# A change to a kernel

A Trainium2 kernel in raw Bass. Each change is traced through the code before it is run; then its result is given, and at the end why.

## The inputs

From the reference program:

~~~python
D_MODEL = 2048
BATCH = 1
SEQ = 512
DEPTH = 1
P_DIM = 256
CONV_CH = 1024
CONV_WIDTH = 31
ATTN_HEADS = 8
ATTN_HEAD_DIM = 64
ATTN_V_DIM = 2 * ATTN_HEAD_DIM
Q_BLOCK = 128
N_BRANCHES = 2
PEER_HEADS = 8
PEER_N_KEYS = 128
PEER_N_EXPERTS = PEER_N_KEYS * PEER_N_KEYS
PEER_KEY_DIM = 256
PEER_HALF = PEER_KEY_DIM // 2
PEER_TOPK = 16
TOKEN_BLOCK = 128
LN_EPS = 1e-5
ALPHA = (2.0 * DEPTH) ** 0.25
BETA = (8.0 * DEPTH) ** -0.25
COL_CONV = 2 * CONV_CH
COL_Q = ATTN_HEADS * 2 * ATTN_HEAD_DIM
COL_K = ATTN_HEADS * 2 * ATTN_HEAD_DIM
COL_V = ATTN_HEADS * ATTN_V_DIM
COL_GATE = N_BRANCHES * D_MODEL
IN_COLS = COL_CONV + COL_Q + COL_K + COL_V + COL_GATE
SPLITS = (COL_CONV, COL_CONV + COL_Q, COL_CONV + COL_Q + COL_K, COL_CONV + COL_Q + COL_K + COL_V)
kernel_name = "hybrid_conv_diffattn_peer_deepnorm"
~~~

The reference program's inputs, by name, type and shape:

~~~text
x: float32 [1, 512, 2048]
p: float32 [1, 1, 512, 256]
w_in: float32 [1, 2048, 9216]
b_gate: float32 [1, 4096]
conv_dw_w: float32 [1, 31, 1, 1024]
conv_dw_b: float32 [1, 1024]
conv_ln_g: float32 [1, 1024]
conv_ln_b: float32 [1, 1024]
conv_w_out: float32 [1, 1024, 2048]
attn_lambda_q1: float32 [1, 64]
attn_lambda_k1: float32 [1, 64]
attn_lambda_q2: float32 [1, 64]
attn_lambda_k2: float32 [1, 64]
attn_subln_g: float32 [1, 128]
attn_w_o: float32 [1, 1024, 2048]
w_out: float32 [1, 2048, 2048]
ln1_g: float32 [1, 2048]
ln1_b: float32 [1, 2048]
peer_w_q: float32 [1, 2048, 2048]
peer_sub_keys: float32 [1, 8, 2, 128, 128]
peer_u: float32 [1, 16384, 2048]
peer_v: float32 [1, 16384, 2048]
ln2_g: float32 [1, 2048]
ln2_b: float32 [1, 2048]
ple_w_proj: float32 [1, 256, 2048]
ple_w_gate: float32 [1, 2048, 2048]
ple_b_gate: float32 [1, 2048]
~~~

## The kernel

This version passes the check below. Parts that the changes do not touch are left out, as marked.

~~~python
from contextlib import ExitStack
import concourse.bass as bass
from concourse import mybir
P = 128
F32 = mybir.dt.float32
F32R = mybir.dt.float32r
U32 = mybir.dt.uint32
ALU = mybir.AluOpType
ACT = mybir.ActivationFunctionType
AX = mybir.AxisListType
D = 2048
T = 512
TT = T // P
KD = D // P
CH = 1024
NH = 8
W = 31
NK = 128
TOPK = 16
PH = 8
ALPHA = 2.0 ** 0.25
LAM0 = 0.2
EPS = 1e-5
# ... lines 24 to 27 left out
U4 = 2 * PH
U5 = 128
U6 = 128
U7 = 2
# ... lines 32 to 37 left out
B5 = B4 + 2 * U4
B6 = B5 + 2 * U5
B7 = B6 + 2 * U6
B8 = B7 + 2 * U7
NB = B8 + 2 * U8
NU = NB // 2
AHEAD = 4
FIRST_GATE_TAIL = 3 * NH
TD = T - P
NX = 32
TU = TD - NX
NJ = P // NX
NP = PH * TOPK
NRT = 6
PRE = 10
POST = PRE + 8 * NRT
RING = 4
NXP = NP // NJ
NUP = NXP + NP
NTG = 24
TILE_DOTS = [j % 4 != 3 for j in range(32)]
POST_DOTS = [j % 5 != 4 and j < 20 for j in range(4 * (64 - POST))]
assert sum(TILE_DOTS) == NTG and NTG * NRT + sum(POST_DOTS) == NUP and NTG % RING == 0
assert NTG < NXP <= 2 * NTG
PUTS = 3 * NP
PUT_ROW = [6 + 154 * j // PUTS for j in range(PUTS)]
SUM_BLOCKS = 204
LEAD = 2
DVE_LO = B5 + 4 * PRE
C_BIAS, C_LNG, C_LNB, C_SLOPE, NCPAR = W, W + 1, W + 2, W + 3, W + 5
V_LN1G, V_LN1B, V_LN2G, V_LN2B, V_PLEB, V_BG, V_SUB = 0, 16, 32, 48, 64, 80, 112
NPV = 113
def build(nc, ws, xT, pT, cpar, pvec, lamT, keysT, u_tab, v_tab, out):
    out2 = out.rearrange("b t d -> (b t) d")
    gate_sp = nc.dram_tensor("gate_spill", (2 * KD, P, T), F32).ap()
    eg_sp = nc.dram_tensor("expert_spill", (NK, P, 2, TD), F32).ap()
    eg_flat = eg_sp.rearrange("k p c (t o) -> (k p c t) o", o=1)
    with ExitStack() as ctx:
        def sem(name):
            return ctx.enter_context(nc.semaphore(name))
        KB = 1024
        base = 16512
        size = 212832 - 64
        ctx.enter_context(nc.sbuf_tensor("arena", [P, size // 4], F32))
        def at(name, offset, shape, dt=F32):
            n = 4
            for s in shape[1:]:
                n *= s
            assert offset + n <= size, (name, offset + n, size)
            return nc.alloc_sbuf_tensor_at(name, shape, dt, offset=base + offset)
        o_raw, o_whi, o_wlo, o_ahi, o_alo, o_r, o_s, o_c = [
            k * KB for k in (0, 16, 32, 48, 80, 112, 144, 176)]
        raw = at("raw", o_raw, [P, 2, 2, 1024])
        whi = at("whi", o_whi, [P, 4, 1024], F32R)
        wlo = at("wlo", o_wlo, [P, 4, 1024], F32R)
        ahi = at("ahi", o_ahi, [P, KD, T], F32R)
        alo = at("alo", o_alo, [P, KD, T], F32R)
# ... lines 95 to 106 left out
        yacc = at("yacc", o_s + 24 * KB, [P, D])
        phi = at("phi", o_ahi + 24 * KB, [P, 2, T], F32R)
        plo = at("plo", o_ahi + 28 * KB, [P, 2, T], F32R)
        eT = at("eT", o_s, [P, KD, T])
        c = [o_c]
        def small(name, shape, dt=F32):
            n = 4
            for s in shape[1:]:
                n *= s
            t = at(name, c[0], shape, dt)
            c[0] += (n + 31) // 32 * 32
            return t
# ... lines 119 to 127 left out
        sub8 = small("sub8", [P, 1])
        eps = small("eps", [P, 1])
        gcol = small("gcol", [P, TD // P])
        o_phase = c[0]
# ... lines 132 to 151 left out
        zero = small("zero", [P, TD])
        assert c[0] <= size
        c[0] = o_s
        qT = small("qT", [P, T])
# ... lines 156 to 159 left out
        aT = small("aT", [P, 2, T])
        assert c[0] <= o_s + 16 * KB
        c[0] = o_phase
        sq = small("sq", [P, 2, T])
        std = small("std", [P, T])
        rstd = small("rstd", [P, T])
        nrm = small("nrm", [P, 2, T])
        assert c[0] <= o_after_ln
        c[0] = o_after_ln
        gl = small("gl", [P, 2, 2, T])
        mt = small("mt", [P, T])
        xr = small("xr", [P, 2, T])
        msum = small("msum", [P, T])
        assert c[0] <= size
        keys = at("keys", o_after_ln, [P, 2 * PH, NK])
        c[0] = o_phase
        s4 = small("s4", [P, TT, NK])
        s4b = small("s4b", [P, TT, NK])
        cand = small("cand", [P, TT, TOPK * TOPK])
        assert c[0] <= o_after_ln
        c[0] = o_after_ln + 8 * KB
        qs = small("qs", [P, 2, T])
        assert c[0] <= size
        c[0] = o_s
        top = small("top", [P, 2, TT, TOPK])
# ... lines 185 to 197 left out
        i1n = small("i1n", [P, TT, PH, TOPK])
        i2n = small("i2n", [P, TT, PH, TOPK])
        gn = small("gn", [P, TT, PH, TOPK])
        gsum = small("gsum", [P, TT * PH])
        grcp = small("grcp", [P, TT * PH])
        assert c[0] <= o_c
        c[0] = o_phase
        gd = small("gd", [P, NP])
        idf = small("idf", [P, NP])
        idx = small("idx", [P, NP], U32)
        hd = small("hd", [P, NP])
        xg = small("xg", [P, 2, NXP])
        hx = small("hx", [P, NXP])
        goff = small("goff", [P, TD // P, NP], U32)
        gval = small("gval", [P, TD // P, NP])
        o_route = c[0]
        gflat = small("gflat", [P, TD // P, NP])
        gone = small("gone", [P, TD // P, NP])
        same = small("same", [P, 2, NP])
        xsrc = small("xsrc", [P, 2, NP])
        c[0] = o_route
        hg = small("hg", [P, 2, 2, 2, TD])
        wt = small("wt", [P, TD])
        o_route_end = c[0]
        c[0] = max(c[0], o_after_ln + 8 * KB)
        hst = small("hst", [P, 2, TD])
        msum2 = at("msum2", c[0] - 3 * KB, [P, T])
        o_p = c[0]
        assert c[0] <= size
        c[0] = o_p
        pin = small("pin", [P, 2, T])
        assert c[0] <= size
        c[0] = o_after_ln
        sig = small("sig", [P, 2, T])
        yT = small("yT", [P, 2, T])
        yn = small("yn", [P, 2, TT, P])
        assert c[0] <= size
        ps = [ctx.enter_context(nc.psum_tensor(f"bank{i}", [P, T], F32)) for i in range(4)]
        quad = ctx.enter_context(nc.psum_tensor("quad", [P, D], F32))
        ps += [quad[:, i * T:(i + 1) * T] for i in range(4)]
        ps_s, ps_t, ps_x, ps_o = ps[2:4], ps[4:6], ps[6], ps[7]
        raw_in = [sem("raw_in0"), sem("raw_in1")]
        hi_done = sem("hi_done")
# ... lines 241 to 283 left out
        sum_ok = sem("sum_ok")
        put = [sem(f"put{a}") for a in range(TD // P)]
        evac5 = sem("evac5")
# ... lines 287 to 304 left out
        w_ok = sem("w_ok")
        evac6 = sem("evac6")
        p_in = sem("p_in")
        p_ok = sem("p_ok")
# ... lines 309 to 316 left out
        def _(sp):
            def load_unit(u, s):
                nxt = sp.snap(u + 2)
                sp.wait_ge(lo_done, 2 * u + 2)
                sp.dma_start(raw[:, s], ws[nxt]).then_inc(raw_in[s], 16)
# ... lines 322 to 338 left out
            def load_gates(j, s):
                j = sp.snap(j)
                sp.dma_start(gl[:, s, 0], gate_sp[j]).then_inc(gl_in[s], 16)
                sp.dma_start(gl[:, s, 1], gate_sp[j + KD]).then_inc(gl_in[s], 16)
# ... lines 343 to 355 left out
            def load_x(j, s):
                j = sp.snap(j)
                sp.dma_start(xr[:, s], xT[:, j]).then_inc(xr_in[s], 16)
# ... lines 359 to 370 left out
            def expert_loads(first, n):
                with sp.Fori(0, n) as i:
                    for s in range(2):
                        load_unit(2 * i + first + (B4 // 2 + s), s)
            def load_hg(k, s):
                k2 = sp.snap(k * 2)
                sp.dma_start(hg[:, s], eg_sp[bass.ds(k2, 2)].rearrange("k p c t -> p k c t")
                             ).then_inc(hg_in[s], 16)
            expert_loads(0, U4 // 2 + POST)
            for k in range(2 * (64 - POST)):
                load_unit(B5 // 2 + 2 * POST + k, k % 2)
                if k == 2:
                    sp.dma_start(pin[:], pT).then_inc(p_in, 16)
                if k == 6:
                    for a in range(TD // P):
                        sp.wait_ge(put[a], 16 * NP)
                    for s in range(2):
                        sp.wait_ge(gelu_out[s], 16 * 4)
                    for s in range(2):
                        load_hg(s, s)
                if k in (9, 10):
                    sp.wait_ge(w_ok, 2 * (k - 7) - 2)
                    load_hg(k - 7, k - 9)
            def group_loads(g, first=False, hg_pairs=4):
                for k in range(8):
                    if first and k in (0, 2):
                        for s in range(2):
                            sp.wait_ge(gelu_out[s], 16 * (6 if k == 0 else U5 // 2))
                    if first and k == 0:
                        for pair in range(2):
                            sp.wait_ge(w_ok, 6 + 2 * pair)
                            load_hg(4 + pair, pair)
                    load_unit(g * 8 + (B6 // 2 + k), k % 2)
                    if k % 2 == 1 and k // 2 < hg_pairs:
                        sp.wait_ge(w_ok, g * 8 + (8 + k + 1))
                        load_hg(sp.snap(g * 4 + (6 + k // 2)), k // 2 % 2)
            group_loads(0, first=True)
            with sp.Fori(1, 14) as g:
                group_loads(g)
            group_loads(14, hg_pairs=2)
            for k in range(8):
                load_unit(B6 // 2 + 15 * 8 + k, k % 2)
            with sp.Fori(0, (U7 + U8) // 2 - 1) as i:
                for s in range(2):
                    load_unit(2 * i + (B7 // 2 + s), s)
            for s in range(2):
                sp.wait_ge(out_done[s], 16 * KD // 2)
        @block.gpsimd
        def _(pool):
            nc.gpsimd.memset(ones[:], 1.0)
            nc.gpsimd.memset(eps[:], EPS)
            nc.gpsimd.memset(zero[:], 0.0)
            nc.gpsimd.iota(gcol[:], [[P, TD // P]], base=TD, channel_multiplier=1,
# ... lines 424 to 428 left out
            nc.gpsimd.iota(nd[:], [[1, T]], base=-(T - P), channel_multiplier=-1,
                           allow_small_or_imprecise_dtypes=True)
            pool.drain()
            nc.gpsimd.affine_select(out=ident[:], in_=ident[:], compare_op=ALU.not_equal, fill=1.0,
                                    base=0, pattern=[[-1, P]], channel_multiplier=1)
            nc.gpsimd.affine_select(out=nd[:], in_=nd[:], compare_op=ALU.is_ge, fill=-1e30,
                                    base=T - P, pattern=[[-1, T]], channel_multiplier=1)
            pool.drain().then_inc(const_ok, 1)
            def lo_part(b, s):
                pool.wait_ge(hi_done, b + 1)
                nc.gpsimd.tensor_tensor(wlo[:, s], raw[:, s // 2, s % 2], whi[:, s].bitcast(F32),
                                        ALU.subtract).then_inc(lo_done, 1)
            def lo_parts(first, n):
                with pool.Fori(0, n // 4) as i:
                    for s in range(4):
                        lo_part(4 * i + (first + s), s)
            def spread_picks():
                pool.wait_ge(xsrc_ok, 1)
                for j in range(NJ):
                    pool.dma_start(xg[j * NX:(j + 1) * NX], xsrc[P - NX:P, :, j * NXP:(j + 1) * NXP]
                                   ).then_inc(xg_in, 16)
            def put_gate(a, n):
                if n == 0:
                    pool.wait_ge(offs_ok, 1)
                    pool.wait_ge(zero_out, 16 * NK // 4)
                pool.wait_ge(sum_ok, (n // TOPK * 2 + a) * TOPK + n % TOPK + 1 if a < 2 else 2 * NP + n + 1)
                if n % TOPK == 0 and n:
                    pool.wait_ge(put[a], 16 * n)
                nc.gpsimd.indirect_dma_start(
                    eg_flat, bass.IndirectOffsetOnAxis(ap=goff[:, a, n:n + 1], axis=0),
                    gval[:, a, n:n + 1], None).then_inc(put[a], 16)
            def extra_gates():
                pool.wait_ge(hx_w, 1)
                for j in range(NJ):
                    pool.dma_start(gone[P - NX:P, TU // P, j * NXP:(j + 1) * NXP],
                                   hx[j * NX:(j + 1) * NX]).then_inc(xw_in, 16)
            def put_gates(n):
                if n == 3 * NTG + RING:
                    extra_gates()
                for j in range(PUTS):
                    if PUT_ROW[j] == n:
                        if j < 2 * NP:
                            put_gate(j // TOPK % 2, j // (2 * TOPK) * TOPK + j % TOPK)
                        else:
                            put_gate(TU // P, j - 2 * NP)
            def gather_u():
                for n in range(NUP):
                    if n >= RING:
                        pool.wait_ge(rows_used, n - RING + 1)
                    at_col = xg[:, 0, n:n + 1].bitcast(U32) if n < NXP else idx[:, n - NXP:n - NXP + 1]
                    nc.gpsimd.indirect_dma_start(
                        urows[:, n % RING], None, u_tab,
                        bass.IndirectOffsetOnAxis(ap=at_col, axis=0)).then_inc(rows_in[n % RING], 16)
                    put_gates(n)
            def gather_v():
                pool.wait_ge(blk_done, B6)
                for n in range(NP):
                    if n >= RING:
                        pool.wait_ge(rows_used, NUP + n - RING + 1)
                    nc.gpsimd.indirect_dma_start(
                        vrows[:, n % RING], None, v_tab,
                        bass.IndirectOffsetOnAxis(ap=idx[:, n:n + 1], axis=0)).then_inc(rows_in[n % RING], 16)
            lo_parts(0, DVE_LO)
            spread_picks()
            pool.wait_ge(offs_ok, 1)
            pool.wait_ge(xg_in, 16 * NJ)
            gather_u()
            gather_v()
            pool.wait_ge(lo_done, B7)
            lo_parts(B7, NB - B7)
        @block.tensor
        def _(pe):
            def three(ps_out, hi, lo, xh, xl, first, last):
                pe.matmul(ps_out, hi, xh, start=first, stop=False)
                pe.matmul(ps_out, hi, xl, start=False, stop=False)
                return pe.matmul(ps_out, lo, xh, start=False, stop=last)
            def one_block(b, s, bank, half, wait_x=None, n=T):
                pe.wait_ge(lo_done, b + 1)
                for k in range(8):
                    kk = 8 * half + k
                    if wait_x is not None:
                        pe.wait_ge(wait_x, kk + 1)
                    t = slice(k * P, (k + 1) * P)
                    mm = three(ps[bank][:, 0:n], whi[:, s, t], wlo[:, s, t], ahi[:, kk, 0:n],
                               alo[:, kk, 0:n], kk == 0, kk == KD - 1)
                mm.then_inc(blk_done, 1)
            def norm_mean(i, total):
                pe.wait_ge(ln[i]["sum"], 1)
                pe.matmul(ps_x[:], ones[:], total[:], start=True, stop=True).then_inc(ln[i]["mean"], 1)
            def first_units(b, wait_x):
                for half in range(2):
                    pe.wait_ge(lo_done, b + half + 3)
                    for k in range(8):
                        pe.wait_ge(wait_x, 8 * half + k + 1)
                        t, kk = slice(k * P, (k + 1) * P), 8 * half + k
                        for u in range(2):
                            mm = three(ps[u][:], whi[:, 2 * u + half, t], wlo[:, 2 * u + half, t],
                                       ahi[:, kk], alo[:, kk], kk == 0, kk == KD - 1)
                            if k == 7 and u == 0:
                                mm.then_inc(blk_done, 1)
                mm.then_inc(blk_done, 2)
            def norm_var(i, n):
                for k in range(n):
                    pe.wait_ge(ln[i]["sqr"], k + 1)
                    mm = pe.matmul(ps_o[:], ones[:], sq[:, k % 2], start=(k == 0), stop=(k == n - 1))
                    mm.then_inc(ln[i]["sqr_used"], 1)
# ... lines 535 to 537 left out
            def scores(h, b):
                if b == 0:
                    pe.wait_ge(evac1, 8 * h + 4)
                else:
                    pe.wait_ge(s_free, 4 * h + b)
                for m in range(2):
                    r = slice(64 * m, 64 * m + 64)
                    mm = pe.matmul(ps_s[m][:, 0:(b + 1) * P], qT[r, b * P:(b + 1) * P],
                                   kT[r, 0:(b + 1) * P], start=True, stop=True)
                mm.then_inc(s_full, 1)
            def turn_v(h):
                pe.wait_ge(evac1, 8 * h + 5)
                for k in range(TT):
                    mm = pe.transpose(ps_o[:, k * P:(k + 1) * P], vT[:, k * P:(k + 1) * P], ident[:])
                mm.then_inc(vtr_full, 1)
            def turn_a(h, b):
                pe.wait_ge(a_ok, 4 * h + b + 1)
                if b >= 2:
                    pe.wait_ge(aT_ok, 4 * h + b - 1)
                for k in range(b + 1):
                    mm = pe.transpose(ps_t[b % 2][:, k * P:(k + 1) * P], aN[:, k * P:(k + 1) * P], ident[:])
                mm.then_inc(t_full, 1)
            def weigh_v(h, b):
                if b == 0:
                    pe.wait_ge(vn_ok, h + 1)
                pe.wait_ge(aT_ok, 4 * h + b + 1)
                for k in range(b + 1):
                    mm = pe.matmul(ps_o[:, b * P:(b + 1) * P], aT[:, b % 2, k * P:(k + 1) * P],
                                   vn[:, k], start=(k == 0), stop=(k == b))
                if b == TT - 1:
                    mm.then_inc(o_full, 1)
            def turn_o(h):
                pe.wait_ge(on_ok, h + 1)
                for k in range(TT):
                    mm = pe.transpose(ps_x[:, k * P:(k + 1) * P], on[:, k * P:(k + 1) * P], ident[:])
                mm.then_inc(oT_full, 1)
            pe.wait_ge(setup_ok, 1)
            def head(h, first=False):
                for n in range(16):
                    if n % 2 == 0:
                        pe.wait_ge(evac1, 8 * h + n // 2 + 1)
                    one_block(16 * h + n, n % 4, n // 2 % 2, n % 2,
                              wait_x=x_pair if first and n < 2 else None)
                    if n == 4:
                        scores(h, 0)
# ... lines 583 to 618 left out
            def branch_unit(j, s, wait_x=False):
                for half, (xh, xl) in enumerate(((swhi, swlo), (oThi, oTlo))):
                    pe.wait_ge(lo_done, 2 * j + (B2 + half + 1))
                    for k in range(8):
                        if wait_x and half == 0:
                            pe.wait_ge(ln[0]["lo_ok"], k + 1)
                        t = slice(k * P, (k + 1) * P)
                        w = 2 * s + half
                        mm = three(ps[w][:], whi[:, w, t], wlo[:, w, t], xh[:, k], xl[:, k], k == 0, k == 7)
                    mm.then_inc(blk_done, 1)
# ... lines 629 to 636 left out
            def out_unit(j, s, first=False):
                if not first:
                    pe.wait_ge(res_ok, j - 1)
                for half in range(2):
                    one_block(2 * j + (B3 + half), 2 * s + half, s, half,
                              wait_x=mix_ok if first and s == 0 else None)
            pe.wait_ge(evac2, U2)
            out_unit(0, 0, first=True)
# ... lines 645 to 650 left out
            def key_scores(hc, s):
                pe.wait_ge(evac4, hc + 1)
                for a in range(TT):
                    mm = pe.matmul(ps_s[s][:, a * P:(a + 1) * P], qs[:, s, a * P:(a + 1) * P],
                                   keys[:, hc], start=True, stop=True)
                mm.then_inc(sc_full, 1)
            def query_pair(i, second=False):
                for s in range(2):
                    for half in range(2):
                        one_block(4 * i + (B4 + 2 * s + half), 2 * s + half, s, half)
                        if second and s == 0 and half == 0:
                            pe.wait_ge(sc_free, 1)
                            key_scores(0, 0)
                        if half == 0:
                            pe.wait_ge(sc_free, 2 * i + s)
                            key_scores(2 * i + (s - 1), 1 - s)
# ... lines 667 to 673 left out
            def expert_step(i):
                for s in range(2):
                    pe.wait_ge(evac5, i * 2 + (s + 1))
                    for half in range(2):
                        one_block(i * 4 + (B5 + 2 * s + half), 2 * s + half, s, half, n=TU)
            pe.wait_ge(evac4, U4)
            pe.wait_ge(sc_free, U4)
            key_scores(U4 - 1, 1)
            expert_step(0)
            pe.wait_ge(x1e_ok, 1)
            for k in range(KD):
                mm = pe.transpose(quad[:, k * P:(k + 1) * P], x1e[:, k, TD:T], ident[:])
            mm.then_inc(x1e_full, 1)
            expert_step(1)
            pe.wait_ge(x1e_ok, 2)
            for k in range(KD):
                mm = pe.transpose(quad[:, k * P:(k + 1) * P], res[:, k, TD:T], ident[:])
            mm.then_inc(x1t_full, 1)
            with pe.Fori(2, 64) as i:
                expert_step(i)
            def value_group(g, q):
                for u in range(8):
                    pe.wait_ge(evac6, g * 8 + (u + 1))
                    for half in range(2):
                        b, s = g * 16 + (B6 + 2 * u + half), 2 * (u % 2) + half
                        pe.wait_ge(lo_done, b + 1)
                        for k in range(8):
                            if u == 0 and half == 0:
                                pe.wait_ge(w_ok, g * 8 + (k + 1))
                            t = slice(k * P, (k + 1) * P)
                            mm = three(ps[s][:, 0:TD], whi[:, s, t], wlo[:, s, t],
                                       xwhi[q][:, k], xwlo[q][:, k], k == 0, k == 7)
                        mm.then_inc(blk_done, 1)
            pe.wait_ge(evac5, 2 + U5)
            with pe.Fori(0, 8) as i:
                for q in range(2):
                    value_group(2 * i + q, q)
            def project(n, first_bank, after=None):
                pe.wait_ge(lo_done, B7 + n + 1)
                for j in range(4):
                    if n == 1:
                        pe.wait_ge(yacc_used, j + 1)
                    for k in range(2):
                        t = slice((2 * j + k) * P, (2 * j + k + 1) * P)
                        mm = three(ps[first_bank + j][:], whi[:, n, t], wlo[:, n, t],
                                   phi[:, k], plo[:, k], k == 0, k == 1)
                    if j == 1 and after is not None:
                        after()
                mm.then_inc(blk_done, 1)
            def mean_of_x2():
                pe.wait_ge(evac7, 8)
                norm_mean(2, msum2)
            pe.wait_ge(evac6, 2 + U6)
            pe.wait_ge(p_ok, 1)
            project(0, 0)
            pe.wait_ge(yacc_ok, 1)
            for q in range(4):
                for k in range(4):
                    d = slice((4 * q + k) * P, (4 * q + k + 1) * P)
                    mm = pe.transpose(ps[4 + q][:, k * P:(k + 1) * P], yacc[:, d], ident[:])
            mm.then_inc(yacc_full, 1)
            project(1, 4)
# ... lines 736 to 740 left out
            def turn_y(m, s):
                pe.wait_ge(y_ok, m + 1)
                pe.wait_ge(yn_ok, m + 1)
                for a in range(TT):
                    mm = pe.transpose(ps_t[s][:, a * P:(a + 1) * P], yT[:, s, a * P:(a + 1) * P], ident[:])
                mm.then_inc(yT_full, 1)
            def ple_pair(i, second=False):
                for s in range(2):
                    pe.wait_ge(evac8, 2 * i + (s - 1))
                    for half in range(2):
                        one_block(4 * i + (B8 + 2 * s + half), 2 * s + half, s, half)
                        if second and s == 0:
                            turn_y(half, half)
                        elif half == 0:
                            turn_y(2 * i + (s - 1), 1 - s)
            first_units(B8, ln[2]["lo_ok"])
            pe.wait_ge(evac7, KD)
            ple_pair(1, second=True)
            with pe.Fori(2, U8 // 2) as i:
                ple_pair(i)
            turn_y(U8 - 1, 1)
        @block.scalar
        def _(act):
            def hi_part(b, s, unit=None):
                nxt = b + AHEAD
                act.wait_ge(blk_done, b + 1)
                act.wait_ge(raw_in[s // 2], unit)
                act.activation(whi[:, s], raw[:, s // 2, s % 2], ACT.Copy).then_inc(hi_done, 1)
            def step(b, s):
                hi_part(b, s, (b - s) * 4 + 32)
            def norm_squares(i, n, src):
                for k in range(n):
                    act.wait_ge(ln[i]["cent"], k + 1)
                    if k >= 2:
                        act.wait_ge(ln[i]["sqr_used"], k - 1)
                    act.activation(sq[:, k % 2], src[:, k], ACT.Square).then_inc(ln[i]["sqr"], 1)
                act.wait_ge(ln[i]["sqr_used"], n)
                act.activation(std[:], ps_o[:], ACT.Sqrt, bias=eps[:], scale=1.0 / (n * P)
                               ).then_inc(ln[i]["std_ok"], 1)
            def norm_affine(i, n, dst, hi, func, gain, bias, between=None):
                for k in range(n):
                    if between is not None:
                        between(k)
                    act.wait_ge(ln[i]["scaled"], k + 1)
                    act.activation(dst[:, k], nrm[:, k % 2], func, bias=bias(k), scale=gain(k)
                                   ).then_inc(ln[i]["affine"], 1)
                    act.drain()
                    act.activation(hi[:, k], dst[:, k], ACT.Copy).then_inc(ln[i]["hi_ok"], 1)
            act.sem_inc(evac1, 2)
            act.sem_inc(evac5, 2)
            act.sem_inc(yn_ok, 2)
            act.wait_ge(lam_sum, 1)
            act.activation(lame[:], ps_x[:, 0:2], ACT.Exp).then_inc(lam_exp, 1)
            for s in range(4):
# ... lines 795 to 799 left out
                act.wait_ge(raw_in[s // 2], 16)
                act.activation(whi[:, s], raw[:, s // 2, s % 2], ACT.Copy).then_inc(hi_done, 1)
            act.wait_ge(setup_ok, 1)
            def softmax_exp(h, b):
                act.wait_ge(max_ok, 4 * h + b + 1)
                n = (b + 1) * P
                for m in range(2):
                    e = act.activation(sc[:, m, 0:n], sc[:, m, 0:n], ACT.Exp, bias=nmx[:, m:m + 1],
                                       accum_out=sums[:, m:m + 1])
                act.drain().then_inc(exp_ok, 1)
            def take_aT(h, b):
                act.wait_ge(t_full, 4 * h + b + 1)
                n = (b + 1) * P
                act.copy(aT[:, b % 2, 0:n], ps_t[b % 2][:, 0:n]).then_inc(aT_ok, 1)
            def take_gate(g, bank, slot):
                act.activation(gout[:, slot], ps[bank][:], ACT.Sigmoid, bias=pv[:, bass.ds(g + V_BG, 1)]
                               ).then_inc(evac1, 1)
                act.drain()
                act.dma_start(gate_sp[g], gout[:, slot]).then_inc(gate_out[slot], 16)
            def take_o(h):
                act.wait_ge(oT_full, h + 1)
                act.activation(oTf[:], ps_x[:], ACT.Copy, scale=sub8[:])
                act.drain()
                act.activation(oThi[:, h], oTf[:], ACT.Copy).then_inc(oT_hi, 1)
            def head(h, first=False):
                for n in range(16):
                    step(16 * h + n, n % 4)
                    if n == 4 and not first:
                        take_o(h - 1)
                    if n == 1:
                        act.mul(qT[:], ps[0][:], 0.125).then_inc(evac1, 1)
                    if n == 3:
                        act.copy(kT[:], ps[1][:]).then_inc(evac1, 1)
                    if n == 5:
                        act.copy(vT[:], ps[0][:]).then_inc(evac1, 1)
                        softmax_exp(h, 0)
                    if n == 6:
                        act.wait_ge(vtr_full, h + 1)
                        act.copy(vn[:].rearrange("p a b -> p (a b)"), ps_o[:]).then_inc(vn_ok, 1)
                    if n == 7:
                        act.copy(glu[:, W - 1:], ps[1][:]).then_inc(evac1, 1)
                        softmax_exp(h, 1)
                    if n == 8:
                        take_aT(h, 0)
                    if n == 9:
                        act.activation(sg[:], ps[0][:], ACT.Sigmoid).then_inc(evac1, 1)
                        act.drain().then_inc(sg_ok, 1)
                        softmax_exp(h, 2)
# ... lines 848 to 896 left out
            with act.Fori(0, PH) as i:
                for s in range(4):
                    step(4 * i + (B4 + s), s)
                    if s % 2 == 1:
                        act.copy(qs[:, s // 2], ps[s // 2][:]).then_inc(evac4, 1)
            def expert_step(i, first=False):
                for s in range(4):
                    step(i * 4 + (B5 + s), s)
                    if s % 2 == 1:
                        u = s // 2
                        if not first:
                            act.wait_ge(gelu_out[u], i * 16)
                        else:
                            act.activation(hst[:, u, TU:TD], ones[:, 0:NX], ACT.Copy)
                        act.activation(hst[:, u, 0:TU], ps[u][:, 0:TU], ACT.Gelu_apprx_tanh).then_inc(evac5, 1)
                        act.drain()
                        act.dma_start(eg_sp[i * 2 + u, :, 0], hst[:, u]).then_inc(gelu_out[u], 16)
            act.copy(x1e[:, :, TD:T].rearrange("p k (j t) -> p k j t", j=NJ),
                     res[:, :, TU:TD].unsqueeze(2).broadcast_to((P, KD, NJ, NX))).then_inc(x1e_ok, 1)
            expert_step(0, first=True)
            act.wait_ge(x1e_full, 1)
# ... lines 918 to 933 left out
            def take_e(n, first_bank):
                for j in range(4):
                    act.copy(eT[:, 4 * n + j], ps[first_bank + j][:]).then_inc(evac7, 1)
            for n in range(3):
                step(B7 + n, n)
# ... lines 939 to 944 left out
            def take_y(m, s, first=False):
                act.wait_ge(yT_full, m + 1)
                if not first:
                    act.wait_ge(out_done[s], (m - s) * 8)
                act.copy(yn[:, s].rearrange("p a b -> p (a b)"), ps_t[s][:]).then_inc(yn_ok, 1)
                act.drain()
                act.dma_start(out2.rearrange("(a p) (j d) -> j p a d", p=P, d=P)[m], yn[:, s]
                              ).then_inc(out_done[s], 16)
# ... lines 953 to 972 left out
        def _(dve):
# ... lines 974 to 1010 left out
            def o_low(h):
                dve.wait_ge(oT_hi, h + 1)
                dve.tensor_tensor(oTlo[:, h], oTf[:], oThi[:, h].bitcast(F32), ALU.subtract
                                  ).then_inc(oT_lo, 1)
# ... lines 1015 to 1066 left out
            def after_conv(k):
                dve.tensor_tensor(swlo[:, k], conv[:, k], swhi[:, k].bitcast(F32), ALU.subtract
                                  ).then_inc(ln[0]["lo_ok"], 1)
            norm(0, NH, conv, after_conv)
            dve.wait_ge(zero_out, 16 * NK // 4)
            with dve.Fori(0, U2 // 2) as i:
                for s in range(2):
                    dve.wait_ge(gl_in[s], 32 * i + 32)
                    dve.wait_ge(blk_done, 4 * i + (B2 + 2 * s + 2))
                    dve.tensor_tensor(gl[:, s, 0], gl[:, s, 0], ps[2 * s][:], ALU.mult)
                    dve.tensor_tensor(gl[:, s, 1], gl[:, s, 1], ps[2 * s + 1][:], ALU.mult).then_inc(evac2, 1)
                    dve.drain()
                    dve.tensor_tensor(mt[:], gl[:, s, 0], gl[:, s, 1], ALU.add)
# ... lines 1080 to 1082 left out
                    dve.tensor_tensor(alo[:, 2 * i + s], mt[:], ahi[:, 2 * i + s].bitcast(F32),
                                      ALU.subtract).then_inc(mix_ok, 1)
            def residual_pair(i, first=False):
                for s in range(2):
                    dve.wait_ge(xr_in[s], 16 * i + 16)
                    dve.wait_ge(blk_done, 4 * i + (B3 + 2 * s + 2))
                    dve.scalar_tensor_tensor(res[:, 2 * i + s], xr[:, s], ALPHA, ps[s][:],
                                             ALU.mult, ALU.add).then_inc(res_ok, 1)
                    dve.drain()
                    if first and s == 0:
                        dve.tensor_copy(msum[:], res[:, 0])
                    else:
                        dve.tensor_tensor(msum[:], msum[:], res[:, 2 * i + s], ALU.add)
# ... lines 1096 to 1098 left out
            def after_ln1(k):
                dve.tensor_tensor(alo[:, k], res[:, k], ahi[:, k].bitcast(F32), ALU.subtract
                                  ).then_inc(ln[1]["lo_ok"], 1)
# ... lines 1102 to 1155 left out
            grows = gn[:].rearrange("p t h k -> p (t h) k")
            dve.tensor_tensor(grows, rows, rows[:, :, 0:1].broadcast_to((P, TT * PH, TOPK)), ALU.subtract
                              ).then_inc(soft_in, 1)
            dve.wait_ge(soft_exp, 1)
# ... lines 1160 to 1171 left out
            dve.drain()
            mine = TU // P
            assert TU % P == P - NX
            dve.scalar_tensor_tensor(idf[:], i1n[:, mine].rearrange("p h k -> p (h k)"), float(NK),
                                     i2n[:, mine].rearrange("p h k -> p (h k)"), ALU.mult, ALU.add)
# ... lines 1177 to 1180 left out
            dense = slice(0, TD // P)
            dve.scalar_tensor_tensor(gflat[:].rearrange("p a n -> p (a n)"),
                                     i2n[:, dense].rearrange("p a h k -> p (a h k)"), float(NK),
                                     i1n[:, dense].rearrange("p a h k -> p (a h k)"), ALU.mult, ALU.add)
            dve.tensor_copy(gone[:].rearrange("p a n -> p (a n)"),
                            gn[:, dense].rearrange("p a h k -> p (a h k)"))
            dve.drain()
            for a in range(TD // P):
                dve.tensor_scalar(gflat[:, a], gflat[:, a], 2.0 * TD, gcol[:, a:a + 1], ALU.mult, ALU.add)
            dve.drain()
            dve.tensor_copy(goff[:].rearrange("p a n -> p (a n)"), gflat[:].rearrange("p a n -> p (a n)"))
            dve.drain().then_inc(offs_ok, 1)
            dve.wait_ge(xg_in, 16 * NJ)
            def lo_part(b, s):
                dve.wait_ge(hi_done, b + 1)
                dve.tensor_tensor(wlo[:, s], raw[:, s // 2, s % 2], whi[:, s].bitcast(F32),
                                  ALU.subtract).then_inc(lo_done, 1)
            def dot(n, m, s):
                dve.wait_ge(rows_in[s], 16 * m + 16)
                dve.scalar_tensor_tensor(urows[:, s], urows[:, s], 1.0, quad[:], ALU.mult, ALU.mult,
                                         accum_out=hd[:, bass.ds(n, 1)]).then_inc(rows_used, 1)
            def extra_dot(n):
                dve.wait_ge(rows_in[n % RING], 16 * (n // RING) + 16)
                rows = urows[:, n % RING].rearrange("p (k d) -> p k d", k=KD)
                dve.scalar_tensor_tensor(rows, rows, 1.0, x1e[:, :, TD:T], ALU.mult, ALU.mult,
                                         accum_out=hx[:, n:n + 1]).then_inc(rows_used, 1)
                if n == NXP - 1:
                    dve.drain().then_inc(hx_ok, 1)
            def sum_gate(j):
                if j < 2 * NP:
                    a, n = j // TOPK % 2, j // (2 * TOPK) * TOPK + j % TOPK
                else:
                    a, n = TU // P, j - 2 * NP
                if j == 2 * NP:
                    dve.wait_ge(xw_in, 16 * NJ)
                here = slice(0, n // TOPK * TOPK + TOPK)
                dve.scalar_tensor_tensor(same[:, j % 2, here], gflat[:, a, here], gflat[:, a, n:n + 1], gone[:, a, here],
                                         ALU.is_equal, ALU.mult, accum_out=gval[:, a, n:n + 1]
                                         ).then_inc(sum_ok, 1)
            def sum_gates(block):
                dve.drain()
                for j in range(PUTS * block // SUM_BLOCKS, min(PUTS, PUTS * (block + 1) // SUM_BLOCKS)):
                    sum_gate(j)
            def expert_tile(t, extra=False):
                n = 0
                def next_dot():
                    nonlocal n
                    if extra and NTG * t + n < NXP:
                        extra_dot(NTG * t + n)
                    else:
                        dot(NTG * t + (n - NXP), NTG // RING * t + n // RING, n % RING)
                    n += 1
                for j, with_dot in enumerate(TILE_DOTS):
                    lo_part(32 * t + (DVE_LO + LEAD + j), (j + LEAD) % 4)
                    sum_gates(32 * t + j)
# ... lines 1236 to 1258 left out
            def expert_weights(g, k, q):
                s = k // 2 % 2
                dve.drain()
                dve.wait_ge(hg_in[s], g * 32 + 16 * (k // 4 + 1))
                dve.tensor_tensor(wt[:], hg[:, s, k % 2, 0], hg[:, s, k % 2, 1], ALU.mult)
                dve.drain()
                dve.tensor_copy(xwhi[q][:, k], wt[:])
                dve.drain()
                dve.tensor_tensor(xwlo[q][:, k], wt[:], xwhi[q][:, k].bitcast(F32), ALU.subtract
                                  ).then_inc(w_ok, 1)
            def add_rows(n, m, s, first=False):
                dve.drain()
                dve.wait_ge(rows_in[s], 16 * m + (16 + 16 * NUP // RING))
                w = hd[:, bass.ds(n, 1)]
                if first:
                    dve.tensor_scalar(yacc[:], vrows[:, s], w, None, ALU.mult).then_inc(rows_used, 1)
                else:
                    dve.scalar_tensor_tensor(yacc[:], vrows[:, s], w, yacc[:], ALU.mult, ALU.add
                                             ).then_inc(rows_used, 1)
            for k in range(8):
                expert_weights(0, k, 0)
                if k >= 5:
                    lo_part(B6 + k - 5, k - 5)
            lo_part(B6 + 3, 3)
            dve.wait_ge(blk_done, B6)
            dve.wait_ge(p_in, 16)
            dve.tensor_copy(phi[:], pin[:])
            dve.drain()
            dve.tensor_tensor(plo[:], pin[:], phi[:].bitcast(F32), ALU.subtract).then_inc(p_ok, 1)
            dve.wait_ge(hd_gelu, 1)
            dve.tensor_tensor(hd[:], hd[:], gd[:], ALU.mult)
            def add_values(g, q, first=False, last=False):
                for u in range(8):
                    ahead = not last or u < 6
                    if not last:
                        if u == 0:
                            expert_weights(g + 1, 0, 1 - q)
                        if u < 7:
                            expert_weights(g + 1, u + 1, 1 - q)
                    if ahead:
                        lo_part(g * 16 + (B6 + 2 * u + 4), 2 * u % 4)
                    dve.wait_ge(blk_done, g * 16 + (B6 + 2 * u + 2))
                    for n in range(2):
                        r = res[:, 2 * u + n, 0:TD]
                        p = ps[2 * (u % 2) + n][:, 0:TD]
                        if first:
                            ad = dve.scalar_tensor_tensor(r, r, ALPHA, p, ALU.mult, ALU.add)
                        else:
                            ad = dve.tensor_tensor(r, r, p, ALU.add)
                    ad.then_inc(evac6, 1)
                    if last:
                        for n in range(2):
                            dve.drain()
                            if u == 0 and n == 0:
                                dve.tensor_copy(msum2[:, 0:TD], res[:, 0, 0:TD])
                            else:
                                dve.tensor_tensor(msum2[:, 0:TD], msum2[:, 0:TD], res[:, 2 * u + n, 0:TD], ALU.add)
                    if first:
                        for n in range(max(0, 2 * (u - 3)), 2 * (u - 2) if 3 <= u < 7 else 0):
                            add_rows(n, n // RING, n % RING, first=(n == 0))
                    else:
                        add_rows(8 * g + u, 2 * g + u // RING, u % RING)
                    if ahead:
                        lo_part(g * 16 + (B6 + 2 * u + 5), (2 * u + 1) % 4)
            add_values(0, 0, first=True)
            add_values(1, 1)
            with dve.Fori(1, 7) as i:
                for q in range(2):
                    add_values(2 * i + q, q)
            add_values(14, 0)
            add_values(15, 1, last=True)
            dve.drain().then_inc(yacc_ok, 1)
            dve.wait_ge(yacc_full, 1)
            for q in range(4):
                r = res[:, 4 * q:4 * q + 4, TD:T]
                ya = dve.scalar_tensor_tensor(r, r, ALPHA, ps[4 + q][:].rearrange("p (k t) -> p k t", k=4),
                                              ALU.mult, ALU.add)
                ya.then_inc(yacc_used, 1)
            dve.drain()
            dve.tensor_reduce(msum2[:, TD:T], res[:, :, TD:T].rearrange("p k t -> p t k"), AX.X, ALU.add)
            def after_ln2(k):
                dve.tensor_tensor(alo[:, k], res[:, k], ahi[:, k].bitcast(F32), ALU.subtract
                                  ).then_inc(ln[2]["lo_ok"], 1)
            norm(2, KD, res, after_ln2)
# ... lines 1343 to 1348 left out
def kernel(**inputs):
# ... lines 1350 to 1353 left out
    def units(w):
        return w.reshape(2, 8, P, -1, P).transpose(3, 2, 0, 1, 4).reshape(-1, P, 2, 1024)
# ... lines 1356 to 1365 left out
    ws = np.concatenate(heads + [gates[FIRST_GATE_TAIL:], branch, units(a["w_out"][0]),
                                 units(a["peer_w_q"][0]), u, vv, wp, units(a["ple_w_gate"][0])])
    assert ws.shape == (NU, P, 2, 1024)
    slopes = 2.0 ** (-8.0 * np.arange(1, NH + 1) / NH)
    def chunks(x):
        return x.reshape(-1, P).T
# ... lines 1372 to 1390 left out
    args = [nc.dram_tensor(n, x.shape, F32, kind="ExternalInput").ap() for n, x in arrays.items()]
    args.append(nc.dram_tensor("y", (1, T, D), F32, kind="ExternalOutput").ap())
# ... lines 1393 to 1396 left out
~~~

## The check

Each version is built for the chip and then run in the instruction-level simulator with its race detector on. The run must end, and the outputs must be finite and agree with the reference within bounds. A version can fail by a data race, a semaphore race, a deadlock, NaN or inf, wrong values, a read of memory that it has not written, or a refusal by the build. The simulator fills memory that was never written with NaN and refuses most reads of bytes that still belong to an earlier tile.

## Change 1, to the kernel above

~~~diff
--- before.py
+++ after.py
@@ -60,8 +60,13 @@
 assert sum(TILE_DOTS) == NTG and NTG * NRT + sum(POST_DOTS) == NUP and NTG % RING == 0
 assert NTG < NXP <= 2 * NTG
 PUTS = 3 * NP
-PUT_ROW = [6 + 154 * j // PUTS for j in range(PUTS)]
-SUM_BLOCKS = 204
+PUT_ROW = [6 + 140 * j // PUTS for j in range(PUTS)]
+SUM_BLOCKS = 184
+PUT_HEADS = [(a, h) for h in range(6) for a in (0, 1)]
+PUT_HEADS += [(2, 0), (0, 6), (2, 1), (1, 6), (2, 2), (0, 7), (2, 3), (1, 7), (2, 4), (2, 5), (2, 6), (2, 7)]
+PUT_ORDER = [(a, h * TOPK + k) for a, h in PUT_HEADS for k in range(TOPK)]
+assert sorted(PUT_ORDER) == [(a, n) for a in range(TD // P) for n in range(NP)]
+FIRST_EXTRA = PUT_ORDER.index((2, 0))
 LEAD = 2
 DVE_LO = B5 + 4 * PRE
 C_BIAS, C_LNG, C_LNB, C_SLOPE, NCPAR = W, W + 1, W + 2, W + 3, W + 5
@@ -213,7 +218,7 @@
         o_route = c[0]
         gflat = small("gflat", [P, TD // P, NP])
         gone = small("gone", [P, TD // P, NP])
-        same = small("same", [P, 2, NP])
+        same = small("same", [P, 3, NP])
         xsrc = small("xsrc", [P, 2, NP])
         c[0] = o_route
         hg = small("hg", [P, 2, 2, 2, TD])
@@ -388,19 +393,18 @@
                         sp.wait_ge(gelu_out[s], 16 * 4)
                     for s in range(2):
                         load_hg(s, s)
-                if k in (9, 10):
-                    sp.wait_ge(w_ok, 2 * (k - 7) - 2)
-                    load_hg(k - 7, k - 9)
+                if k in (10, 11):
+                    sp.wait_ge(w_ok, 2 * (k - 8) - 2)
+                    load_hg(k - 8, k - 10)
             def group_loads(g, first=False, hg_pairs=4):
                 for k in range(8):
                     if first and k in (0, 2):
                         for s in range(2):
                             sp.wait_ge(gelu_out[s], 16 * (6 if k == 0 else U5 // 2))
-                    if first and k == 0:
-                        for pair in range(2):
-                            sp.wait_ge(w_ok, 6 + 2 * pair)
-                            load_hg(4 + pair, pair)
                     load_unit(g * 8 + (B6 // 2 + k), k % 2)
+                    if first and k < 2:
+                        sp.wait_ge(w_ok, 6 + 2 * k)
+                        load_hg(4 + k, k)
                     if k % 2 == 1 and k // 2 < hg_pairs:
                         sp.wait_ge(w_ok, g * 8 + (8 + k + 1))
                         load_hg(sp.snap(g * 4 + (6 + k // 2)), k // 2 % 2)
@@ -451,7 +455,7 @@
                 if n == 0:
                     pool.wait_ge(offs_ok, 1)
                     pool.wait_ge(zero_out, 16 * NK // 4)
-                pool.wait_ge(sum_ok, (n // TOPK * 2 + a) * TOPK + n % TOPK + 1 if a < 2 else 2 * NP + n + 1)
+                pool.wait_ge(sum_ok, PUT_ORDER.index((a, n)) + 1)
                 if n % TOPK == 0 and n:
                     pool.wait_ge(put[a], 16 * n)
                 nc.gpsimd.indirect_dma_start(
@@ -467,10 +471,7 @@
                     extra_gates()
                 for j in range(PUTS):
                     if PUT_ROW[j] == n:
-                        if j < 2 * NP:
-                            put_gate(j // TOPK % 2, j // (2 * TOPK) * TOPK + j % TOPK)
-                        else:
-                            put_gate(TU // P, j - 2 * NP)
+                        put_gate(*PUT_ORDER[j])
             def gather_u():
                 for n in range(NUP):
                     if n >= RING:
@@ -696,15 +697,17 @@
                     pe.wait_ge(evac6, g * 8 + (u + 1))
                     for half in range(2):
                         b, s = g * 16 + (B6 + 2 * u + half), 2 * (u % 2) + half
+                        bank = 2 * ((u + 1) % 2) + half
+                        if u == 1 and half == 0:
+                            pe.wait_ge(evac5, 2 + U5)
                         pe.wait_ge(lo_done, b + 1)
                         for k in range(8):
                             if u == 0 and half == 0:
                                 pe.wait_ge(w_ok, g * 8 + (k + 1))
                             t = slice(k * P, (k + 1) * P)
-                            mm = three(ps[s][:, 0:TD], whi[:, s, t], wlo[:, s, t],
+                            mm = three(ps[bank][:, 0:TD], whi[:, s, t], wlo[:, s, t],
                                        xwhi[q][:, k], xwlo[q][:, k], k == 0, k == 7)
                         mm.then_inc(blk_done, 1)
-            pe.wait_ge(evac5, 2 + U5)
             with pe.Fori(0, 8) as i:
                 for q in range(2):
                     value_group(2 * i + q, q)
@@ -769,6 +772,7 @@
             def step(b, s):
                 hi_part(b, s, (b - s) * 4 + 32)
             def norm_squares(i, n, src):
+                act.activation(std[:, 0:1], eps[:], ACT.Sqrt)
                 for k in range(n):
                     act.wait_ge(ln[i]["cent"], k + 1)
                     if k >= 2:
@@ -1207,14 +1211,11 @@
                 if n == NXP - 1:
                     dve.drain().then_inc(hx_ok, 1)
             def sum_gate(j):
-                if j < 2 * NP:
-                    a, n = j // TOPK % 2, j // (2 * TOPK) * TOPK + j % TOPK
-                else:
-                    a, n = TU // P, j - 2 * NP
-                if j == 2 * NP:
+                a, n = PUT_ORDER[j]
+                if j == FIRST_EXTRA:
                     dve.wait_ge(xw_in, 16 * NJ)
                 here = slice(0, n // TOPK * TOPK + TOPK)
-                dve.scalar_tensor_tensor(same[:, j % 2, here], gflat[:, a, here], gflat[:, a, n:n + 1], gone[:, a, here],
+                dve.scalar_tensor_tensor(same[:, j % 3, here], gflat[:, a, here], gflat[:, a, n:n + 1], gone[:, a, here],
                                          ALU.is_equal, ALU.mult, accum_out=gval[:, a, n:n + 1]
                                          ).then_inc(sum_ok, 1)
             def sum_gates(block):
@@ -1281,10 +1282,6 @@
                     lo_part(B6 + k - 5, k - 5)
             lo_part(B6 + 3, 3)
             dve.wait_ge(blk_done, B6)
-            dve.wait_ge(p_in, 16)
-            dve.tensor_copy(phi[:], pin[:])
-            dve.drain()
-            dve.tensor_tensor(plo[:], pin[:], phi[:].bitcast(F32), ALU.subtract).then_inc(p_ok, 1)
             dve.wait_ge(hd_gelu, 1)
             dve.tensor_tensor(hd[:], hd[:], gd[:], ALU.mult)
             def add_values(g, q, first=False, last=False):
@@ -1300,7 +1297,7 @@
                     dve.wait_ge(blk_done, g * 16 + (B6 + 2 * u + 2))
                     for n in range(2):
                         r = res[:, 2 * u + n, 0:TD]
-                        p = ps[2 * (u % 2) + n][:, 0:TD]
+                        p = ps[2 * ((u + 1) % 2) + n][:, 0:TD]
                         if first:
                             ad = dve.scalar_tensor_tensor(r, r, ALPHA, p, ALU.mult, ALU.add)
                         else:
@@ -1313,6 +1310,11 @@
                                 dve.tensor_copy(msum2[:, 0:TD], res[:, 0, 0:TD])
                             else:
                                 dve.tensor_tensor(msum2[:, 0:TD], msum2[:, 0:TD], res[:, 2 * u + n, 0:TD], ALU.add)
+                    if first and u == 7:
+                        dve.wait_ge(p_in, 16)
+                        dve.tensor_copy(phi[:], pin[:])
+                        dve.drain()
+                        dve.tensor_tensor(plo[:], pin[:], phi[:].bitcast(F32), ALU.subtract).then_inc(p_ok, 1)
                     if first:
                         for n in range(max(0, 2 * (u - 3)), 2 * (u - 2) if 3 <= u < 7 else 0):
                             add_rows(n, n // RING, n % RING, first=(n == 0))
~~~

### Trace

1. The hunks in order.
- Constants: `PUT_ROW` uses 140, `SUM_BLOCKS` becomes 184, and `PUT_HEADS`, `PUT_ORDER` and `FIRST_EXTRA` are new.
- `same` grows from 2 to 3 slots.
- SP tail: `load_hg` moves from k 9, 10 to 10, 11.
- `group_loads`: hg pairs 4, 5 are loaded after `load_unit` of k 0, 1.
- Pool: `put_gate` waits on `sum_ok` by `PUT_ORDER.index`, and `put_gates` walks `PUT_ORDER`.
- PE `value_group`: PSUM banks swapped by parity of u; the `evac5` wait moves to u == 1.
- ACT `norm_squares`: a one-column Sqrt into `std`.
- DVE `sum_gate`: new order, `xw_in` wait at `FIRST_EXTRA`, slot `j % 3`.
- DVE: the `phi`/`plo` block moves into `add_values(0, 0, first=True)` at u == 7, and `p` reads the swapped banks.

2. The constants by hand. TD = 384, TU = 352, NJ = 4, NP = 128, NXP = 32, NUP = 160, PUTS = 384. `PUT_HEADS` has 12 entries for heads 0 to 5 of a = 0, 1, then 12 more, in which (2, 0) is first. `FIRST_EXTRA` = 12 * 16 = 192. Every a has its heads in ascending order, and the sort assertion holds, since each of 24 (a, h) pairs appears once. The last `PUT_ROW` is 6 + 140*383//384 = 145, below NUP, so every put is issued.

3. Pool's order against `sum_ok`. `sum_gate(j)` increments once per j in order, and `put_gate(*PUT_ORDER[j])` waits for j + 1. The counts agree. `if n % TOPK == 0 and n: pool.wait_ge(put[a], 16 * n)` relies on n ascending per a, which step 2 shows.

4. Where Pool starts the extra gates. `if n == 3 * NTG + RING: extra_gates()` is n = 76. `PUT_ROW[192]` = 6 + 140*192//384 = 76, and `PUT_ROW[191]` = 75. `extra_gates()` is called before the loop over j, so on Pool alone the copies precede put 192. To reach n = 76, Pool must first pass `pool.wait_ge(rows_used, n - RING + 1)` = 73.

5. Where DVE asks for those copies. `if j == FIRST_EXTRA: dve.wait_ge(xw_in, 16 * NJ)` is at j = 192. `sum_gates(block)` takes j from 384*block//184. For block 92 this is 35328/184 = 192 exactly, and block 91 ends before 192. So the wait is in block 92, which `sum_gates(32 * t + j)` reaches at t = 2, j = 28.

6. Question: has DVE supplied 73 `rows_used` by then? `TILE_DOTS` skips j % 4 == 3, so each tile has 24 dots. Tiles 0 and 1 give 48. In tile 2, j = 0..27 has 28 - 7 = 21 dots, total 69. The call of `next_dot()` is in the left-out lines after `sum_gates`. Even if the dot of j = 28 came first, the total would be 70. `assert ... NTG * NRT + sum(POST_DOTS) == NUP` accounts for all 160 dots as 24 per tile plus 16, so no extra dots come ahead of tile 0. The other visible increments of `rows_used` are in `add_rows`, much later.

7. The circle. DVE stops at `xw_in` with 69 or 70 rows used. The only increment of `xw_in` is in `extra_gates`, on Pool at n = 76. With 69 used, Pool issues the gather of n = 72 (wait 69) and stops at n = 73, which needs 70; with 70 it stops at n = 74. Before that, its puts ask for at most `PUT_ROW` 73, that is sums below j = 192, already made, so they do not change the result. The Trainium skill says a semaphore is the only coupling between engines; both streams are in program order here, so neither can move on.

8. Does the old version have this circle? There j = 256 fell at block 136 (384*136//204 = 256), tile 4, j = 8: 96 + 6 = 102 dots, well past 73. The old margin was 29 rows; the new shortfall is three or four. The numbers of the passing code agree with this reading.

9. `hx_w` is no remedy: extra dot 31 falls in tile 1, so `hx_ok` has been given, yet Pool does not get as far as its `hx_w` wait.

10. The rest, briefly. `same`: the three slots take 1536 bytes, so gflat, gone, same and xsrc total 5632, within the 12288 that `hg` takes from the same `o_route`. The limit is not moved.

11. SP loads. `load_unit` at group 0, k = 0 waits `lo_done` B6 + 2, given by `lo_part(B6 + 1)` after weight k = 6. That weight uses pair 3, loaded at k = 11 with `w_ok` 4. Pair 4 then waits `w_ok` 6, pair 5 waits 8, both from the first eight weights. No cycle.

12. Banks. At g = 0, u = 0, banks 2 and 3 are written; `expert_step` uses banks 0 and 1 only (`one_block(..., s, half, n=TU)`), and banks 2, 3 were last `ps_s`, with `pe.wait_ge(sc_free, U4)` met before the last `key_scores`. Its final read precedes the DVE routing work that feeds `w_ok`, awaited at u = 0. u = 1 writes banks 0, 1 after `evac5` 2 + U5. DVE's `p` uses the same formula. With a base of 2 in `evac6`, u = 2 waits 3, after u = 0 was read. `project(0, 0)` waits 2 + U6.

13. `phi`: `p_ok` is still raised once, and PE waits for it only after all of `evac6`. `blk_done` B6 precedes the write, so ahi's last expert use is over. Whether `xwhi` shares those bytes is in left-out lines.

14. The early `act.activation(std[:, 0:1], eps[:], ACT.Sqrt)` writes `std` before the wait on `cent`. Its operand is an SBUF [P, 1] column written by Pool's setup, legal for ScalarE. In the last norm `std` begins at o_phase + 4096, which lies in `gval`, whose puts SP has waited for. For norms 0 and 1 the buffers under o_phase and `norm` itself are left out, so whether an earlier reader is still open cannot be settled here; a race there is possible.

15. Weighing. The mutual wait of steps 5 to 7 occurs on every schedule, since it follows from program order and counts alone. The race of step 14 would come earlier in time but rests on unseen lines. The forecast is that the version stops in expert tile 2, with DVE on `xw_in` and Pool on `rows_used`.

Verdict before the run: it deadlocks (chance of passing: 5 in 100).

### Result

The version deadlocked.

~~~text
DeadlockException: Deadlock detected!
simulate(): machine quiescent with 45 timeline(s) still parked — deadlock:
  core 0 I-10273: parked on SemWait { wait: SyncWait { sync_type: semaphore, id: 202, ant_name: Some("xw_in"), wait_mode: sem_ge_imm, wait_value: Some(64), wait_reg: None }, receive_overhead_ns: 7 }
  core 0 I-12261: parked on SemWait { wait: SyncWait { sync_type: semaphore, id: 103, ant_name: Some("lo_done"), wait_mode: sem_ge_reg, wait_value: None, wait_reg: Some("SP_tmp_423") }, receive_overhead_ns: 0 }
  core 0 I-1827: parked on SemWait { wait: SyncWait { sync_type: semaphore, id: 203, ant_name: Some("rows_used"), wait_mode: sem_ge_imm, wait_value: Some(70), wait_reg: None }, receive_overhead_ns: 8 }
  core 0 I-6209: parked on SemWait { wait: SyncWait { sync_type: semaphore, id: 103, ant_name: Some("lo_done"), wait_mode: sem_ge_reg, wait_value: None, wait_reg: Some("PE_tmp_6206") }, receive_overhead_ns: 29 }
[cut]
~~~

## Trying a fix

Steps 5 to 7 found this circle: DVE is parked on `xw_in` for 64, Pool on `rows_used` for 70, with 69 supplied. `PUT_HEADS` with (2, 0) at 192 sets it off. The first extra sum must follow what lets Pool pass `hx_w` at row 76. Later placement guarantees that without guessing where `hx_w` is raised. The message is cut.

~~~diff
--- before.py
+++ after.py
@@ -64,5 +64,5 @@
 SUM_BLOCKS = 184
 PUT_HEADS = [(a, h) for h in range(6) for a in (0, 1)]
-PUT_HEADS += [(2, 0), (0, 6), (2, 1), (1, 6), (2, 2), (0, 7), (2, 3), (1, 7), (2, 4), (2, 5), (2, 6), (2, 7)]
+PUT_HEADS += [(0, 6), (1, 6), (2, 0), (0, 7), (2, 1), (1, 7), (2, 2), (2, 3), (2, 4), (2, 5), (2, 6), (2, 7)]
 PUT_ORDER = [(a, h * TOPK + k) for a, h in PUT_HEADS for k in range(TOPK)]
 assert sorted(PUT_ORDER) == [(a, n) for a in range(TD // P) for n in range(NP)]
~~~

`FIRST_EXTRA` becomes 224, in block 107, tile 3, j = 11. By then 72 + 9 = 81 dots are done, beyond Pool's 73 and beyond every dot that the passing kernel allowed before `hx_w`. The first extra put is at row 87, after row 76. Heads stay ascending for each a, and totals are unchanged. The remaining risk is a later fault that the deadlock hid, such as the early write to `std` in the last norm or the swapped banks. Chance of passing: 80 in 100.

The patched version passed the check.

The run confirms the forecast: the wait now follows 81 dots, and the check passes; the patched version was not run on a chip. The patch cures the circle and adds no wait. It gives up part of the interleaving: six extra heads, not four, now follow (1, 7). Calling `extra_gates()` earlier would rest on the left-out line that raises `hx_w`. The patch rests on that line too: the raise must come before DVE's wait in block 107. The passing kernel shows that it does: its Pool gathers row 77 only after its `hx_w` wait at n = 76, so at most 77 dots can come before the raise, and 81 dots are beyond all that it allowed. That the raise comes early enough is shown by the run too. The `std` and bank hunks passed along with the rest; no run tested them alone.

## Why change 1 failed

The rule comes from the code: each engine runs its stream in order, so a wait must not stand ahead of the increments that its partner still needs before it can answer. Before the change the order of the sums and their spread over 204 blocks protected these lines: DVE's wait fell in block 136, after 102 dots. A chip would hang too (not run), since the waits are semaphores of the program itself.

The trace in hindsight. The forecast was right. Steps 5 to 7 decided it, and their counts hold. The message settles the alternative of step 6: the sum of j = 28 precedes its dot. The base of 2 in `evac6` and the order of the last `sc_free` read in step 12, and the sharing of `xwhi` in step 13, rested on left-out lines. The early Sqrt of step 14 and the bank swap of step 12 stay in the patched version, whose run reported no race; a simulator pass settles nothing about the chip.

To carry over. When work that waits on another engine is moved earlier in one engine's stream, count how many of its own increments precede the wait and compare that with what the other engine needs to reach the matching increment.
